# A change to a kernel

A Trainium2 kernel in raw Bass. Each change is traced through the code before it is run; then its result is given, and at the end why.

## The inputs

From the reference program:

~~~python
D_MODEL = 1024
BATCH = 1
SEQ = 256
DEPTH = 2
DEC_BATCH = 8
DEC_SEQ = 1
PAST_LEN = 2048
PAGE_SIZE = 128
D_MIX = D_MODEL
W_A = D_MIX // 2
RG_BLOCKS = 8
RG_BW = W_A // RG_BLOCKS
CONV_W = 4
RG_C = 8.0
W_B = D_MIX - W_A
HG_HEADS = 4
HG_DK = W_B // HG_HEADS
HG_DV = W_B // HG_HEADS
HK = HG_HEADS * HG_DK
HG_CHUNK = 64
D_IN = 2 * W_A + 2 * HK + 2 * W_B
D_FF = ((8 * D_MODEL // 3 + 255) // 256) * 256
N_EXPERTS = 8
TOP_K = 2
N_DENSE = (DEPTH + 1) // 2
N_MOE = DEPTH // 2
EPS = 1e-6
kernel_name = "hymba_style_rglru_hgrn2_moe_adaln_decode"
F32 = jnp.float32
_drawn_inputs = setup_inputs
def setup_inputs(seed: int = 0) -> dict:
    key = jax.random.key(seed)
    ks = iter(jax.random.split(key, 40))
    def nrm(shape, scale=1.0):
        return jax.random.normal(next(ks), shape, F32) * scale
    u = jax.random.uniform(next(ks), (DEPTH, W_A), F32, minval=0.9, maxval=0.999)
    s = u ** (1.0 / RG_C)
    rg_lambda = jnp.log(s) - jnp.log1p(-s)
    return {
        "x_prompt": nrm((BATCH, SEQ, D_MODEL)),
        "x_sample": nrm((DEC_BATCH, DEC_SEQ, D_MODEL)),
        "c_prompt": nrm((BATCH, D_MODEL)),
        "c_sample": nrm((DEC_BATCH, D_MODEL)),
        "state_rglru_h": nrm((DEPTH, DEC_BATCH, W_A)),
        "state_rglru_conv": nrm((DEPTH, DEC_BATCH, CONV_W - 1, W_A)),
        "state_hgrn": nrm((DEPTH, DEC_BATCH, HG_HEADS, HG_DK, HG_DV), 0.5),
        "mod_w": nrm((DEPTH, D_MODEL, 6 * D_MODEL), 0.5 * D_MODEL ** -0.5),
        "mod_b": nrm((DEPTH, 6 * D_MODEL), 0.02),
        "norm1_g": 1.0 + nrm((DEPTH, D_MODEL), 0.02),
        "norm2_g": 1.0 + nrm((DEPTH, D_MODEL), 0.02),
        "w_in": nrm((DEPTH, D_MODEL, D_IN), D_MODEL ** -0.5),
        "conv_w": nrm((DEPTH, CONV_W, W_A), CONV_W ** -0.5),
        "conv_b": nrm((DEPTH, W_A), 0.02),
        "rg_wa": nrm((DEPTH, RG_BLOCKS, RG_BW, RG_BW), RG_BW ** -0.5),
        "rg_ba": nrm((DEPTH, W_A), 0.02),
        "rg_wx": nrm((DEPTH, RG_BLOCKS, RG_BW, RG_BW), RG_BW ** -0.5),
        "rg_bx": nrm((DEPTH, W_A), 0.02),
        "rg_lambda": rg_lambda,
        "rg_out_g": 1.0 + nrm((DEPTH, W_A), 0.02),
        "hg_lb_logits": nrm((DEPTH, HK), 0.1),
        "hg_norm_g": 1.0 + nrm((DEPTH, W_B), 0.02),
        "w_out": nrm((DEPTH, D_MIX, D_MODEL), D_MIX ** -0.5),
        "ffn_w1": nrm((N_DENSE, D_MODEL, D_FF), D_MODEL ** -0.5),
        "ffn_w3": nrm((N_DENSE, D_MODEL, D_FF), D_MODEL ** -0.5),
        "ffn_w2": nrm((N_DENSE, D_FF, D_MODEL), D_FF ** -0.5),
        "router_w": nrm((N_MOE, D_MODEL, N_EXPERTS), D_MODEL ** -0.5),
        "moe_w1": nrm((N_MOE, N_EXPERTS, D_MODEL, D_FF), D_MODEL ** -0.5),
        "moe_w3": nrm((N_MOE, N_EXPERTS, D_MODEL, D_FF), D_MODEL ** -0.5),
        "moe_w2": nrm((N_MOE, N_EXPERTS, D_FF, D_MODEL), D_FF ** -0.5),
        "final_g": 1.0 + nrm((D_MODEL,), 0.02),
    }
def setup_inputs(seed=0):
    import zlib
    import numpy as np
    out = dict(_drawn_inputs(seed))
    spreads = {}
    factors = {'norm1_g': 2.754,
     'norm2_g': 4.389,
     'rg_ba': 8.0,
     'rg_bx': 6.847,
     'rg_out_g': 23.43,
     'hg_norm_g': 8.0,
     'final_g': 7.749}
    for name, (base, spread) in spreads.items():
        noise = np.random.default_rng([zlib.crc32(name.encode()), seed]).standard_normal(out[name].shape)
        drawn = base * np.exp(spread * noise) if base else spread * noise
        out[name] = __import__('jax').numpy.asarray(drawn.astype(out[name].dtype))
    for name, factor in factors.items():
        out[name] = (out[name] * factor).astype(out[name].dtype)
    return out
~~~

## The kernel

This version passes the check below. Parts that the changes do not touch are left out, as marked.

~~~python
import concourse.bass as bass
from concourse import mybir
from contextlib import ExitStack
D = 1024
T = 256
NS = 8
N = T + NS
P = 128
KC = D // P
L = 2
WA = 512
AC = WA // P
H = 4
# ... lines 14 to 19 left out
COND = 1 + NS
STRIP = 32
LOT = 128
# ... lines 23 to 27 left out
def trunk(nc, a, o):
# ... lines 29 to 35 left out
    with ctx:
        def sb(name, shape, dt=fp32):
            return ctx.enter_context(nc.sbuf_tensor(name, shape, dt))
        def sem(name):
            return ctx.enter_context(nc.semaphore(name))
# ... lines 41 to 51 left out
        AT = sb("AT", [P, 2, H, P])
        ATx = sb("ATx", [P, H, P])
        vtok = sb("vtok", [P, 2, H, P])
        S = sb("S", [P, NS * H, P])
        oT = sb("oT", [P, H, N])
# ... lines 57 to 65 left out
        ar = sb("ar", [P, 7 * H * N])
        mask = sb("mask", [P, LEVELS, P], mybir.dt.uint8)
        ident = sb("ident", [P, P])
        ones = sb("ones", [P, P])
        mean = {w: sb(f"mean{w}", [P, P]) for w in (D, WA, P)}
        before = sb("before", [P, P])
# ... lines 72 to 76 left out
        picks = sb("picks", [P, 4 * COND])
# ... lines 78 to 82 left out
        outc = sb("outc", [P, 80])
        outr = [sb(f"outr{l}", [80, P]) for l in range(L)]
# ... lines 85 to 128 left out
        ps = [ctx.enter_context(nc.psum_tensor(f"ps{i}", [P, 512], fp32)) for i in range(8)]
        TURNED = [ps[6][:, :]] * (NB - 1) + [ps[1][:, 256:512]]
        u = uT[:, :].rearrange("p (c n) -> p c n", n=N)
        XA, GA, QB, FB, IB, GB = (u[:, 4 * i:4 * i + 4, :] for i in range(6))
        prow = uT[:, 0:5 * P].rearrange("p (t c) -> p t c", c=P)
        xrow = uT[:, 1024:1024 + 3 * D].rearrange("p (t c) -> p t c", c=D)
        cond = cond_flat[:, 0:KC * COND].rearrange("p (k b) -> p k b", b=COND)
# ... lines 136 to 150 left out
        gate_hbm = nc.dram_tensor("gate_rows_hbm", [COND, D], fp32, kind="Internal").ap()
        rt = rt_flat[:, :].rearrange("p (n t e) -> p n t e", t=3, e=NE)
        W4 = H * N
        sqa = ar[:, 0:KC * N].rearrange("p (c n) -> p c n", n=N)
        squares = [yT, sqa, yT, sqa, yT]
        def lot(i):
            return ar[:, i * W4:(i + 1) * W4].rearrange("p (h n) -> p h n", n=N)
        xc, rg, ig, mu, g2 = (lot(i) for i in range(5))
        gt, ag = xc, rg
        yflat = yT[:, :, :].rearrange("p c n -> p (c n)")
        LD = [yflat[:, 1024 * i:1024 * (i + 1)] for i in range(2)]
# ... lines 162 to 167 stand in the diff
        chosen0 = ar[:, 3456:3840].rearrange("p (t j) -> p t j", j=LOT)
        fs = modA[:, :, :].rearrange("p c b -> p (c b)")[:, 0:H * NS].rearrange("p (h b) -> p h b", h=H)
        stmp = ar[:, 4224:4608].rearrange("p (t j) -> p t j", j=LOT)
        fsg, fac = ([ar[:, (FC + i + k) * N:(FC + i + k + 1) * N] for i in range(2)] for k in (0, 2))
        sfin = LW[0][:, 0:512]
        MODB, G1, G2 = 0, 96, 112
        CWW, CB, BA, BX, LAM, OG, LBL, HG, FG = 128, 160, 168, 176, 184, 192, 200, 208, 216
        CS, CP, SCV, SH = 256, 320, 384, 480
        IT = 4 * R
# ... lines 177 to 179 left out
        def mod_columns(n, count=1):
            bank = ps[5 if n % 4 == 3 else 6]
            return bank[:, 2 * COND * n:2 * COND * (n + count)].rearrange("p (c b) -> p c b", b=COND)
        four_rows = ps[7][:, 0:256]
        def four_columns(g):
            o_ = 256 + 8 * COND * (g % 2)
            return ps[COLUMN_BANK[g]][:, o_:o_ + 8 * COND]
        row_home = {"hT": modrow,
                    "vtok": vtok[:, 0].rearrange("p h e -> p (h e)").rearrange("p (i n) -> p i n", i=2),
                    "ar": ar[:, 7 * H * N - 512:].rearrange("p (i n) -> p i n", i=2)}
# ... lines 190 to 200 left out
        s_S = sem("sample_state_loaded")
# ... lines 202 to 215 left out
        s_rs = sem("rsqrt_ready")
# ... lines 217 to 236 left out
        s_gb = sem("gate_b_ready")
# ... lines 238 to 246 left out
        s_v = sem("vtok_ready")
        s_kx = sem("ke_exp")
        s_ke = sem("ke_ready")
        s_kp = sem("ke_transposed")
        s_keT = sem("keT_ready")
        s_sf = sem("final_state_psum")
        s_sfs = sem("final_state_ready")
        s_op = sem("o_psum")
        s_o = sem("o_evacuated")
# ... lines 256 to 262 stand in the diff
        s_y = sem("y_ready")
        s_wp = sem("w_out_psum")
        s_x1 = sem("residual_chunk")
        s_x = sem("x_updated")
        s_oc = sem("vector_outputs")
        s_ocp = sem("vector_outputs_transposed")
        s_or = sem("vector_output_rows")
        s_fhH = sem("h_hi")
        s_fhL = sem("h_lo")
# ... lines 272 to 327 left out
        s_st = sem("states_stored")
# ... lines 329 to 335 left out
        class Chain:
            def __init__(self, eng, s, base=0):
                self.eng, self.s, self.n, self.base = eng, s, 0, base
            def __call__(self, ins):
                self.n += 1
                ins.then_inc(self.s, 1)
# ... lines 342 to 453 left out
        def _(pool):
# ... lines 455 to 507 left out
            pool.dma_start(gate_p[:, :], gate_hbm[0:1, :].broadcast_to([P, D])).then_inc(s_gld, 16)
            pool.dma_start(gate_s[0:NS, :], gate_hbm[1:COND, :]).then_inc(s_gld, 16)
            pool.dma_start(fg_row[:, :], a["final_g"].unsqueeze(0).broadcast_to([P, D])).then_inc(s_gld, 16)
# ... lines 511 to 541 left out
        def _(pe):
            uses = iter(USE_ORDER)
            mm = nc.tensor.matmul
# ... lines 545 to 560 left out
            def turn_rows():
                n = mods[1]
                pe.wait_ge(s_mev, n + 1)
                if MOD_ORDER[n] % 4 == 3:
                    pe.wait_ge(s_rs, 1)
# ... lines 566 to 584 left out
            def project_four(g):
                w = [slab()[:, 0:2048].rearrange("p (k n) -> p k n", k=KC) for _ in range(4)]
                pe.wait_ge(s_mev, FIRST + 4 * g)
                for k in range(KC):
                    for j in range(4):
                        last = mm(four_rows[j * STRIP:(j + 1) * STRIP, :], cond_flat[:, k * COND:k * COND + STRIP],
                                  w[j][:, k, :], start=(k == 0), stop=(k == KC - 1))
                last.then_inc(used, 4)
# ... lines 593 to 662 left out
            def layer(l):
# ... lines 664 to 669 left out
                for j in range(early):
                    if j % 2 == 0:
                        first.append(slab()[:, 0:SLAB].rearrange("p (k n) -> p k n", k=KC))
                    for k in range(EARLY_CHUNKS):
                        pe.wait_ge(s_h, k + 1)
                        mm(ps[EARLY_BANKS[j]][:, 0:N], first[j // 2][:, k, j % 2 * P:(j % 2 + 1) * P], hT[:, k, :],
                           start=(k == 0), stop=False)
                for j in range(early):
                    for k in range(EARLY_CHUNKS, KC):
                        pe.wait_ge(s_h, k + 1)
                        last = mm(ps[EARLY_BANKS[j]][:, 0:N], first[j // 2][:, k, j % 2 * P:(j % 2 + 1) * P],
                                  hT[:, k, :], start=False, stop=(k == KC - 1))
                    last.then_inc(s_up if j % 2 == 0 else used, 1)
                for j in range(early, U):
# ... lines 684 to 689 left out
                    elif j == 2:
                        pe.wait_ge(s_mod, MODS_BEFORE_IN[l])
                    ms = slice(j % 2 * P, (j % 2 + 1) * P)
                    for k in range(KC):
                        if j == 0:
                            pe.wait_ge(s_h, KC * l + k + 1)
                        last = mm(ps[U_BANKS[j % 3]][:, 0:N], w[:, k, ms], hT[:, k, :],
# ... lines 697 to 700 left out
                    if j == 11 and j in FOUR_AFTER[l]:
                        level(l, LEVEL_AFTER[j])
                        project_four(FOUR_AFTER[l][j])
                        continue
                    if j in FOUR_AFTER[l]:
                        pe.wait_ge(s_tg, 8 * (l + 1))
                        project_four(FOUR_AFTER[l][j])
# ... lines 708 to 711 left out
                    if j in V_AFTER:
# ... lines 713 to 717 left out
                        for h in range(H):
                            last = nc.tensor.transpose(ps[7][:, h * P:(h + 1) * P],
                                                       IB[:, h, t * P:(t + 1) * P], ident[:])
# ... lines 721 to 723 left out
                for c in range(AC):
                    last = mm(ps[3][:, 0:N], mean[WA][:], g2[:, c, :], start=(c == 0), stop=(c == AC - 1))
                last.then_inc(s_ms, 1)
                pe.wait_ge(s_v, 2 * l + 2)
                for g in AT_STATE[l]:
                    project_four(g)
                pe.wait_ge(s_ke, l + 1)
                pe.wait_ge(s_lc, (LEVELS + 1) * l + 8)
                for t in range(2):
                    for h in range(H):
                        last = nc.tensor.transpose(ps[4 + t][:, h * P:(h + 1) * P], ke[:, h, t * P:(t + 1) * P],
                                                   ident[:])
                last.then_inc(s_kp, 1)
                pe.wait_ge(s_lc, (LEVELS + 1) * (l + 1))
                pe.wait_ge(s_u, U * (l + 1))
                for g in AT_STATE[l]:
                    turn_four(g)
                for h in range(H):
                    b = ps[h // 2]
                    w = h % 2 * T
                    mm(b[:, w:w + P], vtok[:, 0, h, :], AT[:, 0, h, :], start=True, stop=True)
# ... lines 745 to 786 stand in the diff
                    for m in range(2):
                        c = 2 * g + m
                        if c >= 4:
                            pe.wait_ge(s_x1, KC * l + c - 3)
                        for k in range(KC):
                            last = mm(ps[c % 4][:, 0:N], w[:, k, m * P:(m + 1) * P], yT[:, k, :],
# ... lines 793 to 799 stand in the diff
                        project_four(g)
            def products(out, x, xl, w, wl, start, stop):
                mm(out, x, w, start=start, stop=False)
                mm(out, x, wl, start=False, stop=False)
                return mm(out, xl, w, start=False, stop=stop)
            def dense():
                for d in range(FS):
                    slab()
                    pe.wait_ge(s_fwL, d + 1)
# ... lines 809 to 844 left out
            def keep_busy(bank, count):
                for _ in range(count):
                    mm(bank[:, 0:N], mean[D][:], xT[:, 0, :], start=True, stop=True)
            def turn_tokens(t):
                for q in range(2):
                    for c in range(4):
                        last = nc.tensor.transpose(ps[2 + 2 * t + q][0:ROWS[t], c * P:(c + 1) * P],
                                                   hT[:, 4 * q + c, t * P:t * P + ROWS[t]], ident[:])
                    last.then_inc(s_htp, 1)
            def route():
                pe.wait_ge(s_rtr, 16)
                pe.wait_ge(s_mod, 1 + FOURS)
                pe.wait_ge(s_or, L)
                keep_busy(ps[4], BUSY[0])
                pe.wait_ge(s_lgz, 1)
                for k in range(KC):
                    pe.wait_ge(s_h, 2 * KC + k + 1)
                    for t in range(3):
                        last = mm(ps[LOGITS[t]][0:ROWS[t], 0:NE], hT[:, k, t * P:t * P + ROWS[t]],
# ... lines 864 to 869 left out
                for t in range(3):
                    o_ = ps[0][0:ROWS[t], t * NE:(t + 1) * NE]
                    for s in range(t):
                        mm(o_, ones[:, 0:ROWS[t]], m[:, s, :], start=(s == 0), stop=False)
                    mm(o_, before[0:ROWS[t], 0:ROWS[t]], m[0:ROWS[t], t, :], start=(t == 0), stop=True)
                for t in range(3):
                    last = mm(ps[0][:, 3 * NE:4 * NE], ones[0:ROWS[t], :], m[0:ROWS[t], t, :],
# ... lines 877 to 993 left out
        def _(act_):
            A = nc.scalar.activation
# ... lines 996 to 999 left out
            A(par[:, CS:CS + 64 + KC], ps[0][:, 0:64 + KC], ACT.Copy).then_inc(s_craw, 1)
# ... lines 1001 to 1022 left out
            def mod_row(count):
                for n in range(rowed[0], rowed[0] + count):
                    act_.wait_ge(used, USED["mod", MOD_ORDER[n]])
                    A(row_home["vtok"][:, n % 2, :], mod_rows(n), ACT.Copy).then_inc(s_mev, 1)
                rowed[0] += count
            def copy_rows(groups):
                for g in groups:
                    act_.wait_ge(used, USED["mod", FIRST + 4 * g + 3])
                    A(four_row(g), four_rows, ACT.Copy).then_inc(s_mev, 4)
# ... lines 1032 to 1034 left out
            A(par[:, 384:640], ps[1][:, 256:512], ACT.Copy).then_inc(s_par, 1)
            for c in range(KC):
                act_.wait_ge(s_xTp, c + 1)
                A(xT[:, c, :], ps[2 + c % 4][:, 0:N], ACT.Copy).then_inc(s_xT, 1)
# ... lines 1039 to 1047 left out
            rsqrt(rs[:, :], ps[NORM_BANK[0]][:, 0:N]).then_inc(s_rs, 1)
# ... lines 1049 to 1056 left out
            def layer(l):
                if l:
                    act_.wait_ge(s_ms, 3 * l + 1)
                    rsqrt(rs[:, :], ps[NORM_BANK[2 * l]][:, 0:N]).then_inc(s_rs, 1)
                copy_rows(BEFORE_IN[l][:1])
                add_shift(l, 0)
                copy_rows(BEFORE_IN[l][1:])
                def store_states(l, i):
                    act_.dma_start(o["new_S_sample"][l, 2 * i:2 * i + 2].rearrange("b h d e -> d (b h) e"),
                                   S[:, 2 * i * H:(2 * i + 2) * H, :]).then_inc(s_st if i < 2 else s_st2, 16)
# ... lines 1067 to 1069 left out
                for j in range(U):
# ... lines 1071 to 1076 left out
                    if grp == 0:
                        ch(A(u[:, m, T:N], bank[:, T:N], ACT.Copy))
                        A(xaP[:, m, CW - 1:], bank[:, 0:T], ACT.Copy).then_inc(s_u, 1)
                    else:
                        A(u[:, 4 * grp + m, :], bank[:, 0:N], ACT.Copy).then_inc(s_u, 1)
                    if j in FOUR_AFTER[l]:
                        copy_rows((FOUR_AFTER[l][j],))
                    if j == 3:
                        act_.wait_ge(s_u, U * l + 4)
                        A(FB, FB, ACT.Exp, scale=-1.0).then_inc(s_fe, 1)
                        nc.scalar.preload_act_table_set("natural_log")
                    if j == 6:
                        act_.wait_ge(s_f, l + 1)
                        A(oT[:, :, 0:T], oT[:, :, 0:T], ACT.Ln)
                        A(bT[:, :, :], bT[:, :, :], ACT.Ln, scale=2.0 ** 66).then_inc(s_lnf, 1)
                        nc.scalar.preload_act_table_set("exp_and_others")
                    if j == 7:
                        act_.wait_ge(s_u, U * l + 8)
                        A(g2, QB, ACT.Tanh, scale=0.5).then_inc(s_tq, 1)
                    if j == 8:
                        act_.dma_start(S[:, :, :], a["state_hgrn"][l].rearrange("b h d e -> d (b h) e"))\
                            .then_inc(s_S, 16)
# ... lines 1099 to 1105 left out
                    if j == GATES_AFTER + 1:
# ... lines 1107 to 1109 left out
                        for c in range(AC):
                            ins = A(ag[:, c, :], rg[:, c, :], ACT.Exp, scale=coef[:, l, c:c + 1])
                        ch(ins)
# ... lines 1113 to 1122 left out
                    if j in V_AFTER:
                        t = V_AFTER[j]
                        act_.wait_ge(s_vp, 2 * l + t + 1)
                        A(vtok[:, t, :, :], ps[7][:, :].rearrange("p (h e) -> p h e", h=H), ACT.Copy)\
                            .then_inc(s_v, 1)
                    if j == KE_AFTER:
                        act_.wait_ge(s_b, l + 1)
                        for h in range(H):
                            ins = A(ke[:, h, :], bT[:, h, :], ACT.Exp, scale=-1.0, bias=bT[:, h, T - 1:T])
                        ins.then_inc(s_kx, 1)
                nc.scalar.preload_act_table_set(LN_EXP)
                act_.wait_ge(s_ms, 3 * l + 2)
                rsqrt(rs[:, :], ps[3][:, 0:N]).then_inc(s_rs, 1)
                copy_rows(AT_STATE[l])
                act_.wait_ge(s_kp, l + 1)
                ch(A(keT[:, 0], ps[4][:, :].rearrange("p (h e) -> p h e", h=H), ACT.Copy))
# ... lines 1139 to 1178 stand in the diff
                    act_.wait_ge(s_st, 3 * 16)
                    ffn_slab(0)
                for c in range(KC):
                    act_.wait_ge(s_x1, KC * l + c + 1)
                    square(2 * l + 1, c)
                    if l == 0 and c == SECOND_SLAB:
                        act_.wait_ge(s_st2, 2 * 16)
                        ffn_slab(1)
                if l:
                    act_.wait_ge(s_st, 3 * 16 * L)
# ... lines 1189 to 1192 left out
                rsqrt(rs[:, :], ps[NORM_BANK[2 * l + 1]][:, 0:N]).then_inc(s_rs, 1)
                if l:
                    add_shift(1, 1)
            def vector_stores(l):
                act_.wait_ge(s_or, l + 1)
                for dst, r0, n_ in (
# ... lines 1199 to 1201 left out
                    act_.dma_start(dst, outr[l][r0:r0 + n_, :]).then_inc(s_out, 16)
                    outs[0] += 1
                for b in range(NS):
                    act_.dma_start(o["new_conv_sample"][l, b, CW - 2].rearrange("(c p) -> c p", p=P),
                                   outr[l][48 + 4 * b:52 + 4 * b, :]).then_inc(s_out, 16)
# ... lines 1207 to 1211 left out
            def LN_OUT(h):
                return ar[:, h * N:(h + 1) * N]
            def ffn_slab(d):
                s_, loads, width = FFN_SLOT[d]
                act_.wait_ge(full[s_], 16 * loads)
                if d >= 2:
                    act_.wait_ge(used, FFN + d - 1)
                A(wH[d % 2][:, 0:width], ring[:, s_, 0:width], ACT.Copy).then_inc(s_fwH, 1)
            layer(0)
            act_.wait_ge(s_hs, 1)
            A(fhH[:, :, T:N], hT[:, :, T:N], ACT.Copy).then_inc(s_fhH, 1)
# ... lines 1223 to 1225 left out
            copy_rows(BEFORE_FFN)
            for d in range(2, FS):
                ffn_slab(d)
# ... lines 1229 to 1232 left out
                if d == 15:
                    act_.wait_ge(s_h2z, 1)
                    act_.dma_start(y_hbm[(NE - 1) * LOT:, :].rearrange("(p r) (h d) -> p (r h) d", p=P, h=2),
                                   zero_rows[:, :].unsqueeze(1).broadcast_to([P, 2 * (MAXLOTS + 2 - NE), 512]))\
# ... lines 1237 to 1242 left out
                if d % 2 == 0 and 4 <= d <= 2 * G + 2:
                    g = d // 2 - 2
                    for m in range(2):
                        act_.wait_ge(s_fa, 2 * g + m + 1)
                        A(faH[:, 2 * g + m, :], fac[m], ACT.Copy).then_inc(s_faH, 1)
# ... lines 1248 to 1261 left out
            for n in range(6):
                t, q = divmod(n, 2)
                act_.wait_ge(s_htp, n + 1)
                A(h2H[0:ROWS[t], t, q * 512:(q + 1) * 512], ps[2 + n][0:ROWS[t], :], ACT.Copy).then_inc(s_htk, 1)
# ... lines 1266 to 1270 left out
            def pick():
                for q in range(2):
                    act_.wait_ge(s_gth, q + 1)
                    A(picked[:, q * 512:(q + 1) * 512], ps[2 * q][:, :], ACT.Copy).then_inc(s_pk, 1)
# ... lines 1275 to 1278 left out
            def outputs(n, constant):
# ... lines 1280 to 1282 left out
                for m in range(2):
                    A(yrows[:, m * 512:(m + 1) * 512], ps[4 + m][:, :], ACT.Copy, scale=w).then_inc(s_yt, 1)
# ... lines 1285 to 1288 left out
            def rows_out(n):
# ... lines 1290 to 1292 left out
                A(dst[:, q * 512:(q + 1) * 512], ps[7][0:dst.shape[0], :], ACT.Copy).then_inc(s_xtr, 1)
            def lot_act(i, first, constant=True, final=False):
                slot = slots(act_, i)
                for t in range(first, LS):
# ... lines 1297 to 1307 left out
                    if first and t - 4 in ROWS_AT and ROWS_AT[t - 4] == 7:
                        act_.wait_ge(s_xtr, 8)
                        act_.dma_start(gate_hbm[:, :], gate_p[0:COND, :]).then_inc(s_gst, 16)
# ... lines 1311 to 1350 left out
            for n, t in enumerate(FINAL_ORDER):
# ... lines 1352 to 1356 left out
                A(r, r, ACT.Exp, scale=-0.5).then_inc(s_rs, 1)
            act_.wait_ge(s_rs, 3 * L + 3)
            act_.wait_ge(s_xg, 1)
            A(xr[:, 1, 0:512], xr[:, 1, 0:512], ACT.Copy, scale=rs_row[:, 1:2]).then_inc(s_fr, 1)
            act_.wait_ge(s_xg, 2)
            A(x8[0:NS, :], x8[0:NS, :], ACT.Copy, scale=rs_row[0:NS, 2:3]).then_inc(s_fr, 1)
# ... lines 1363 to 1367 left out
            act_.wait_ge(s_st, 3 * 16 * L)
            act_.wait_ge(s_st2, 2 * 16 * L)
        @block.vector
        def _(dve):
            V = nc.vector
            ch = Chain(dve, c_dve)
            tt, ts, stt = V.tensor_tensor, V.tensor_scalar, V.scalar_tensor_tensor
            V.memset(ar[:, 1024:1536 + P], 1.0).then_inc(s_warm, 1)
# ... lines 1376 to 1428 left out
            def first_modulate(c0, c1):
# ... lines 1430 to 1433 left out
                dve.wait_ge(s_rs, 1)
                ch(tt(hs, xT[:, c, T:N], rs[:, T:N].unsqueeze(1).broadcast_to([P, c1 - c0, NS]), ALU.mult))
                ch(tt(hs, hs, modA[:, c, 1:COND], ALU.mult))
                tt(hs, hs, modT[:, 0, c, 1:COND], ALU.add).then_inc(s_hs0, 1)
# ... lines 1438 to 1449 left out
            def mod_four(g):
                n = FIRST + 4 * g
                dve.wait_ge(s_mtr, n + 4)
                out = modF[:, 2 * n:2 * n + 8, :].rearrange("p (s two) b -> p s two b", two=2)
                src = four_columns(g).rearrange("p (c j b) -> p c j b", c=2, b=COND)
                bias = par[:, MODB + 2 * n:MODB + 2 * n + 8].rearrange("p (s two) -> p s two", two=2)
                for c in range(2):
                    ins = tt(out[:, :, c, :], src[:, c], wide(bias[:, :, c], COND), ALU.add)
                ins.then_inc(s_mod, 1)
# ... lines 1459 to 1462 left out
            def modulate(l, which, gcol, feed=False):
# ... lines 1464 to 1468 left out
                dve.wait_ge(s_rs, 3 * l + (1 if which == 0 else 3))
# ... lines 1470 to 1472 left out
                tt(hs, hs, shf[:, :, 1:COND], ALU.add).then_inc(s_hs, 1)
# ... lines 1474 to 1483 left out
            def residual(l, part, c, bank):
                gate = modT[:, l, (3 * part + 2) * KC + c, :]
                tmp = sm[:, 11, c % 2 * NS:(c % 2 + 1) * NS]
                tt(tmp, bank[:, T:N], gate[:, 1:COND], ALU.mult).then_inc(c_dve, 1)
# ... lines 1488 to 1491 left out
            def layer(l):
# ... lines 1493 to 1501 left out
                for h in range(H):
                    ins = ts(FB[:, h, :], FB[:, h, :], omlb[:, l, h:h + 1], lb[:, l, h:h + 1], ALU.mult, ALU.add)
# ... lines 1504 to 1506 left out
                ts(bT[:, :, :], FB[:, :, 0:T], 2.0 ** -60, None, ALU.min).then_inc(s_f, 1)
# ... lines 1508 to 1511 left out
                for h in range(H):
                    ins = V.tensor_tensor_scan(bT[:, h, :], ones[:, 0:1].broadcast_to([P, T]), oT[:, h, 0:T],
                                               0.0, ALU.mult, ALU.add)
                ins.then_inc(s_b, 1)
# ... lines 1516 to 1525 left out
                def take(v):
# ... lines 1527 to 1533 left out
                    for t in range(2):
                        ins = V.copy_predicated(AT[:, t], mask[:, v, :].unsqueeze(1).broadcast_to([P, H, P]),
                                                ps[2 + 2 * (v % 2) + t][:, :].rearrange("p (h t) -> p h t", h=H))
                    ins.then_inc(s_lc, 1)
                def level(v):
# ... lines 1539 to 1545 left out
                    for h in range(H):
# ... lines 1547 to 1549 left out
                        ins = tt(w4[:, h, :, 0, :], d4[:, h, :, 0, :], ks[:, :, 0, :], ALU.mult)
                    ins.then_inc(s_lw, 1)
# ... lines 1552 to 1564 left out
                ch(stt(QB, g2, 1.0, QB, ALU.add, ALU.mult))
                ts(QB, QB, 0.5, None, ALU.mult).then_inc(s_lw, 1)
# ... lines 1567 to 1574 left out
                for j in range(CW):
# ... lines 1576 to 1579 left out
                    ins = tt(xs, tmp, other, ALU.add)
                    if j < CW - 1:
                        ch(ins)
                ins.then_inc(s_xc, 1)
                if l:
                    dve.wait_ge(s_or, l)
                oc = outc[:, :]
                V.tensor_copy(oc[:, 36:48].rearrange("p (j c) -> p c j", c=AC), xaP[:, :, T:T + 3])
                V.tensor_copy(oc[:, 48:80].rearrange("p (b c) -> p c b", c=AC), XA[:, :, T:N])
                level(2)
                if 11 in FOUR_AFTER[l]:
                    mod_four(FOUR_AFTER[l][11])
# ... lines 1592 to 1599 left out
                ch(V.memset(ag[:, :, 0:1], 0.0))
                ch(V.memset(mu[:, :, 0:1], 1.0))
                ch(stt(ig, ig, 0.5, mu, ALU.mult, ALU.mult))
                hh = mu
                for c in range(AC):
                    ins = V.tensor_tensor_scan(hh[:, c, 0:T], ag[:, c, 0:T], ig[:, c, 0:T], 0.0,
                                               ALU.mult, ALU.add)
                ch(ins)
# ... lines 1608 to 1610 left out
                V.tensor_copy(oc[:, 0:4], hh[:, :, T - 1])
                V.tensor_copy(oc[:, 4:36].rearrange("p (b c) -> p c b", c=AC), hh[:, :, T:N]).then_inc(s_oc, 1)
# ... lines 1613 to 1616 left out
                level(5)
                level(6)
                if 17 in FOUR_AFTER[l]:
                    mod_four(FOUR_AFTER[l][17])
                dve.wait_ge(s_tge, l + 1)
                ch(stt(gt, gt, 1.0, GA, ALU.add, ALU.mult))
                ch(stt(gt, gt, 0.5, hh, ALU.mult, ALU.mult))
                tt(g2, gt, gt, ALU.mult).then_inc(s_zs, 1)
                level(7)
                level(8)
# ... lines 1627 to 1632 stand in the diff
                        par[:, OG + 4 * l + c:OG + 4 * l + c + 1], rs[:, :], ALU.mult, ALU.mult)
                dve.wait_ge(s_tgb, l + 1)
                ins = stt(GB, oT[:, :, :], 1.0, GB, ALU.add, ALU.mult)
                ins.then_inc(s_gb, 1)
                dve.wait_ge(s_gb, l + 1)
                for h in range(H):
                    ts(GB[:, h, :], GB[:, h, :], 0.5, par[:, HG + 4 * l + h:HG + 4 * l + h + 1],
# ... lines 1640 to 1666 stand in the diff
                        dve.wait_ge(used, W_OUT[l] + c // 2 + 1)
                    if c >= 2:
                        dve.wait_ge(s_x1, KC * l + c - 1)
                    ins = residual(l, 0, c, ps[c % 4])
                    ins.then_inc(s_x1, 1)
                    if c > 1:
                        sum_squares(2 * l + 1, c - 1)
                dve.wait_ge(s_x1, KC * (l + 1))
                if l:
                    V.memset(rt[:, :, :, :], 0.0).then_inc(c_dve, 1)
                    ch.n += 1
                    V.memset(ps[0][:, 0:4 * NE], 0.0).then_inc(s_lgz, 1)
                modulate(l, 1, G2, feed=(l == 0))
            def ffn_slab(d):
                s_, _, width = FFN_SLOT[d]
                dve.wait_ge(s_fwH, d + 1)
                tt(wL[d % 2][:, 0:width], ring[:, s_, 0:width], wH[d % 2][:, 0:width].bitcast(fp32),
                   ALU.subtract).then_inc(s_fwL, 1)
# ... lines 1685 to 1695 left out
            for g in BEFORE_FFN:
                mod_four(g)
            for d in range(2, FS):
                ffn_slab(d)
# ... lines 1700 to 1725 left out
            io24 = io8.unsqueeze(1).broadcast_to([P, 3, NE])
# ... lines 1727 to 1731 left out
            for t in range(3):
                ch(V.tensor_copy(LG[0:ROWS[t], t, :], ps[LOGITS[t]][0:ROWS[t], 0:NE]))
            for t in range(3):
                ch(V.max(TOP[:, t, :], LG[:, t, :]))
                ch(V.max_index(ridx[:, t, :], TOP[:, t, :], LG[:, t, :]))
            ch(V.tensor_copy(T0, ridx[:, :, :]))
            tt(OH0, io24, T0[:, :, 0:1].broadcast_to([P, 3, NE]), ALU.is_equal)
            ch(tt(OH1, io24, T0[:, :, 1:2].broadcast_to([P, 3, NE]), ALU.is_equal))
# ... lines 1740 to 1764 left out
            def choice(step):
                for t in range(3):
                    W0, S1 = chosen0[:, t, :], stmp[:, t, :]
                    if step == 0:
                        ts(W0, iota[:, 0:LOT], gsl[:, t, 0:1], None, ALU.is_equal)
                        ins = ts(S1, iota[:, 0:LOT], gsl[:, t, 1:2], None, ALU.is_equal)
                    else:
                        ins = tt(sel[:, t, :], W0, S1, ALU.add)
# ... lines 1773 to 1792 left out
            def table(step):
                if step == 0:
                    V.tensor_copy(yrows[0:NS, :], h2H[LOW_ROW:LOW_ROW + NS, 2, :].bitcast(fp32)).then_inc(s_tbl, 1)
# ... lines 1796 to 1804 left out
                elif step == 1:
# ... lines 1806 to 1813 left out
                    for t in range(3):
                        for j in range(2):
                            ins = ts(slot_hit[:, j, t, :], iota[:, 0:LOT], slot_in[:, t, j:j + 1], None, ALU.is_equal)
                    ins.then_inc(s_tbl, 1)
                elif step == 2:
                    dve.wait_ge(s_xtp, 1)
                    ch(V.tensor_copy(tb[:, 0:2 * MAXLOTS], ps[7][:, 0:2 * MAXLOTS]))
                    V.tensor_copy(tok_idx, tok_of).then_inc(s_tbl, 1)
# ... lines 1822 to 1828 left out
                else:
# ... lines 1830 to 1835 left out
                    if i == MAXLOTS - NE - 1:
                        V.tensor_copy(tab[:, 1:1 + MAXLOTS - NE], sm[:, 15, 0:MAXLOTS - NE]).then_inc(s_tab, 1)
# ... lines 1838 to 1848 left out
            def lot_dve(i, first, final=False):
                for t in range(first, LS):
# ... lines 1851 to 1875 left out
                    if final and t == PLACE_AT:
                        dve.wait_ge(s_lst, 1)
                        for k in range(3):
                            ins = ts(placed[:, k * P:(k + 1) * P], iota[:, :], float(P * k), last_tok, ALU.add, ALU.is_equal)
                        ins.then_inc(s_plc, 1)
# ... lines 1881 to 1906 left out
            for t, q in ((0, 0), (0, 1), (1, 1)):
                dve.wait_ge(s_rs, 3 * L + 2 + t)
# ... lines 1909 to 1923 left out
AT_SQUARES = ((3,), ())
AT_ROOTS = ((4,), (9,))
# ... lines 1926 to 1951 left out
    use = list(load)
# ... lines 1953 to 2009 left out
def kernel(**inputs):
# ... lines 2011 to 2014 left out
    arrays, ins, outs = {}, {}, {}
    for name in _INS:
        x = np.ascontiguousarray(inputs[name])
        arrays[f"in_{name}"] = x
        ins[name] = nc.dram_tensor(f"in_{name}", x.shape, mybir.dt.from_np(x.dtype), kind="ExternalInput").ap()
    for name, shape in _OUTS:
        outs[name] = nc.dram_tensor(f"out_{name}", shape, mybir.dt.float32, kind="ExternalOutput").ap()
# ... lines 2022 to 2024 left out
~~~

## The check

Each version is built for the chip and then run in the instruction-level simulator with its race detector on. The run must end, and the outputs must be finite and agree with the reference within bounds. A version can fail by a data race, a semaphore race, a deadlock, NaN or inf, wrong values, a read of memory that it has not written, or a refusal by the build. The simulator fills memory that was never written with NaN and refuses most reads of bytes that still belong to an earlier tile.

## Change 1, to the kernel above

~~~diff
--- before.py
+++ after.py
@@ -162,6 +162,10 @@
         LW = [ar[:, 5 * W4 + 1024 * i:5 * W4 + 1024 * (i + 1)] for i in range(2)]
         keT = LW[1].rearrange("p (t h d) -> p t h d", t=2, h=H)
         ke = oT[:, :, :].rearrange("p h n -> p (h n)")[:, 0:1024].rearrange("p (h t) -> p h t", h=H)
+        orow = ar[:, W4:W4 + 1024].rearrange("p (r n) -> p r n", r=2)
+        qk = ar[:, W4 + 1024:W4 + 1024 + H * NS]
+        vqk = ar[:, W4 + 1024 + H * NS:W4 + 1024 + 2 * H * NS]
+        qf = yflat[:, 2048:2048 + H * (NS - 1) + STRIP]
         vbk = [ar[:, 2 * W4 + 512 * i:2 * W4 + 512 * (i + 1)].rearrange("p (g e) -> p g e", e=P) for i in range(2)]
         hgH, hgL = (x[:, :].rearrange("p (c j) -> p c j", j=LOT) for x in (hH, hL))
         sg, ac = ar[:, 2048:2560], ar[:, 2560:3072]
@@ -256,7 +260,11 @@
         s_vb = sem("v_broadcast")
         s_vbd = sem("v_broadcast_used")
         s_vk = sem("v_times_k")
+        s_qf = sem("sample_q_times_f")
+        s_sr = sem("sample_rows_psum")
+        s_sre = sem("sample_rows_copied")
         s_osp = sem("o_sample_psum")
+        s_osd = sem("o_sample_ready")
         s_os = sem("o_squared")
         s_oms = sem("o_mean_square")
         s_ors = sem("o_rsqrt")
@@ -745,42 +753,60 @@
                     mm(b[:, w + P:w + T], vtok[:, 0, h, :], ATx[:, h, :], start=True, stop=False)
                     last = mm(b[:, w + P:w + T], vtok[:, 1, h, :], AT[:, 1, h, :], start=False, stop=True)
                 last.then_inc(s_op, 1)
+                pe.wait_ge(s_S, 16 * (l + 1))
+                pe.wait_ge(s_qf, l + 1)
+                pe.wait_ge(s_rs, 3 * l + 2)
+                for r in range(2):
+                    for k in range(4):
+                        b = 4 * r + k
+                        last = mm(ps[2 + r][k * STRIP:(k + 1) * STRIP, :], qf[:, H * b:H * b + STRIP],
+                                  S[:, H * b:H * (b + 1), :].rearrange("p h e -> p (h e)"), start=True, stop=True)
+                    last.then_inc(s_sr, 1)
                 pe.wait_ge(s_keT, l + 1)
                 for h in range(H):
                     for t in range(2):
                         last = mm(ps[5][:, h * P:(h + 1) * P], keT[:, t, h, :], vtok[:, t, h, :],
                                   start=(t == 0), stop=(t == 1))
                 last.then_inc(s_sf, 1)
-                pe.wait_ge(s_rs, 3 * l + 2)
-                for b in range(NS + 2):
-                    if b < NS:
-                        if b >= 2:
-                            pe.wait_ge(s_vk, NS * l + b - 1)
-                        for h in range(H):
-                            last = mm(ps[2 + b % 2][:, h * P:(h + 1) * P],
-                                      IB[:, h, T + b:T + b + 1].broadcast_to([P, P]), ident[:],
-                                      start=True, stop=True)
-                        last.then_inc(s_vb, 1)
-                    if b >= 2:
-                        pe.wait_ge(s_vbd, NS * l + b - 1)
-                        for h in range(H):
-                            c = h * NS + b - 2
-                            last = mm(ps[4][:, c:c + 1], S[:, (b - 2) * H + h, :],
-                                      QB[:, h, T + b - 2:T + b - 1], start=True, stop=True)
+                pe.wait_ge(s_oc, l + 1)
+                nc.tensor.transpose(ps[4][0:80, 256:256 + P], outc[:, :], ident[:]).then_inc(s_ocp, 1)
+                mm(ps[4][:, 32:32 + H * NS], ones[:, :], qk, start=True, stop=True)
+                for r in range(2):
+                    pe.wait_ge(s_sre, 2 * l + r + 1)
+                    for h in range(H):
+                        last = mm(ps[4][:, 8 * h + 4 * r:8 * h + 4 * r + 4], orow[:, r, h * P:(h + 1) * P],
+                                  picks[:, :].rearrange("p (s c) -> p c s", c=COND)[:, h, :], start=True, stop=True)
                 last.then_inc(s_osp, 1)
-                for g in AT_SQUARES[l]:
-                    project_four(g)
+                def spread_v(b):
+                    if b == 0:
+                        pe.wait_ge(s_sfs, l + 1)
+                    elif b == 1:
+                        pe.wait_ge(s_osd, l + 1)
+                        pe.wait_ge(s_or, l + 1)
+                    else:
+                        pe.wait_ge(s_vk, NS * l + b - 1)
+                    for h in range(H):
+                        ins = nc.tensor.transpose(ps[5 - b % 2][:, h * P:(h + 1) * P],
+                                                  IB[:, h, T + b:T + b + 1].broadcast_to([P, P]), ident[:])
+                    ins.then_inc(s_vb, 1)
+                spread_v(0)
+                spread_v(1)
                 pe.wait_ge(s_os, l + 1)
                 for h in range(H):
                     last = mm(ps[h][:, 0:N], mean[P][:], yT[:, AC + h, :], start=True, stop=True)
                 last.then_inc(s_oms, 1)
                 for g in AT_SQUARES[l]:
+                    project_four(g)
+                spread_v(2)
+                spread_v(3)
+                for g in AT_SQUARES[l]:
                     turn_four(g)
                 for g in AT_ROOTS[l]:
                     project_four(g)
+                spread_v(4)
+                for g in AT_ROOTS[l]:
                     turn_four(g)
-                pe.wait_ge(s_oc, l + 1)
-                nc.tensor.transpose(ps[4][0:80, 0:P], outc[:, :], ident[:]).then_inc(s_ocp, 1)
+                spread_v(5)
                 pe.wait_ge(s_y, l + 1)
                 for g in range(4):
                     w = slab()[:, 0:2048].rearrange("p (k n) -> p k n", k=KC)
@@ -793,7 +819,11 @@
                                       start=(k == 0), stop=(k == KC - 1))
                         if m == 0:
                             last.then_inc(s_wp, 1)
+                            if g == 0:
+                                spread_v(6)
+                                spread_v(7)
                     last.then_inc(used, 1)
+                pe.wait_ge(s_vk, NS * (l + 1))
                 mean_square(2 * l + 1)
                 if l == 0:
                     for g in BEFORE_FFN:
@@ -1139,40 +1169,47 @@
                 A(keT[:, 1], ps[5][:, :].rearrange("p (h e) -> p h e", h=H), ACT.Copy).then_inc(s_keT, 1)
                 act_.wait_ge(s_u, U * (l + 1))
                 A(oT[:, :, :], GB, ACT.Tanh, scale=0.5).then_inc(s_tgb, 1)
+                act_.wait_ge(s_oc, l + 1)
+                for r in range(2):
+                    act_.wait_ge(s_sr, 2 * l + r + 1)
+                    A(orow[:, r], ps[2 + r][:, :], ACT.Copy).then_inc(s_sre, 1)
                 act_.wait_ge(s_sf, l + 1)
                 A(sfin, ps[5][:, :], ACT.Copy).then_inc(s_sfs, 1)
-                act_.wait_ge(s_sfs, l + 1)
-                act_.dma_start(o["new_S_prompt"][l, 0].rearrange("h d e -> d h e"),
-                               sfin.rearrange("p (h e) -> p h e", h=H)).then_inc(s_st, 16)
+                act_.wait_ge(s_ocp, l + 1)
+                A(outr[l][:, :], ps[4][0:80, 256:256 + P], ACT.Copy).then_inc(s_or, 1)
                 act_.wait_ge(s_op, l + 1)
-                for b in range(NS):
+                act_.wait_ge(s_gb, l + 1)
+                A(oT[:, 0:2, 0:T], ps[0][:, :].rearrange("p (h t) -> p h t", h=2), ACT.Copy)
+                A(oT[:, 2:4, 0:T], ps[1][:, :].rearrange("p (h t) -> p h t", h=2), ACT.Copy)
+                def scale_v(b):
                     act_.wait_ge(s_vb, NS * l + b + 1)
                     if b >= 2:
                         act_.wait_ge(s_vbd, NS * l + b - 1)
                     for h in range(H):
-                        ins = A(vbk[b % 2][:, h, :], ps[2 + b % 2][:, h * P:(h + 1) * P], ACT.Copy,
+                        ins = A(vbk[b % 2][:, h, :], ps[5 - b % 2][:, h * P:(h + 1) * P], ACT.Copy,
                                 scale=FB[:, h, T + b:T + b + 1])
                     ins.then_inc(s_vk, 1)
-                    if b == 0:
-                        act_.wait_ge(s_gb, l + 1)
-                        A(oT[:, 0:2, 0:T], ps[0][:, :].rearrange("p (h t) -> p h t", h=2), ACT.Copy)
-                        A(oT[:, 2:4, 0:T], ps[1][:, :].rearrange("p (h t) -> p h t", h=2), ACT.Copy)
                     if b % 2 and b > 1:
                         store_states(l, b // 2 - 1)
-                act_.wait_ge(s_osp, l + 1)
-                ch(A(oT[:, :, T:N], ps[4][:, 0:H * NS].rearrange("p (h b) -> p h b", h=H), ACT.Copy))
+                act_.wait_ge(s_osd, l + 1)
                 A(yT[:, AC:, :], oT[:, :, :], ACT.Square).then_inc(s_os, 1)
-                copy_rows(AT_SQUARES[l])
-                act_.wait_ge(s_vbd, NS * (l + 1))
-                store_states(l, NS // 2 - 1)
+                scale_v(0)
+                act_.wait_ge(s_sfs, l + 1)
+                act_.dma_start(o["new_S_prompt"][l, 0].rearrange("h d e -> d h e"),
+                               sfin.rearrange("p (h e) -> p h e", h=H)).then_inc(s_st, 16)
                 nc.scalar.preload_act_table_set(LN_EXP)
                 act_.wait_ge(s_oms, l + 1)
                 for h in range(H):
                     ch(A(LN_OUT(h), ps[h][:, 0:N], ACT.Ln, bias=eps[:, 0:1]))
                 A(ar[:, 0:W4], ar[:, 0:W4], ACT.Exp, scale=-0.5).then_inc(s_ors, 1)
+                copy_rows(AT_SQUARES[l])
+                for b in range(1, 4):
+                    scale_v(b)
                 copy_rows(AT_ROOTS[l])
-                act_.wait_ge(s_ocp, l + 1)
-                A(outr[l][:, :], ps[4][0:80, 0:P], ACT.Copy).then_inc(s_or, 1)
+                for b in range(4, NS):
+                    scale_v(b)
+                act_.wait_ge(s_vbd, NS * (l + 1))
+                store_states(l, NS // 2 - 1)
                 if l:
                     vector_stores(l)
                 if l == 0:
@@ -1627,6 +1664,9 @@
                 take(LEVELS)
                 dve.wait_ge(s_kx, l + 1)
                 tt(ke, ke, FB[:, :, 0:T], ALU.mult).then_inc(s_ke, 1)
+                V.memset(qf[:, H * NS:], 0.0)
+                tt(qf[:, 0:H * NS].rearrange("p (b h) -> p h b", h=H), QB[:, :, T:N], fs, ALU.mult)
+                tt(qk.rearrange("p (h b) -> p h b", h=H), QB[:, :, T:N], FB[:, :, T:N], ALU.mult).then_inc(s_qf, 1)
                 dve.wait_ge(s_rs, 3 * l + 2)
                 for c in range(AC):
                     stt(yT[:, c, :], gt[:, c, :],
@@ -1640,27 +1680,40 @@
                        ALU.mult, ALU.mult)
                 for g in AT_STATE[l]:
                     mod_four(g)
-                dve.wait_ge(s_S, 16 * (l + 1))
-                for b in range(NS):
+                dve.wait_ge(s_osp, l + 1)
+                ch(tt(vqk.rearrange("p (h b) -> p h b", h=H), ps[4][:, 32:32 + H * NS].rearrange("p (h b) -> p h b", h=H),
+                      IB[:, :, T:N], ALU.mult))
+                tt(oT[:, :, T:N], ps[4][:, 0:H * NS].rearrange("p (h b) -> p h b", h=H),
+                   vqk.rearrange("p (h b) -> p h b", h=H), ALU.add).then_inc(s_osd, 1)
+                def new_state(b):
                     dve.wait_ge(s_vk, NS * l + b + 1)
                     for h in range(H):
                         i = b * H + h
                         ins = stt(S[:, i, :], S[:, i, :], fs[:, h, b:b + 1], vbk[b % 2][:, h, :], ALU.mult, ALU.add)
                     ins.then_inc(s_vbd, 1)
-                for g in AT_SQUARES[l]:
-                    mod_four(g)
+                new_state(0)
                 dve.wait_ge(s_ors, l + 1)
                 ch(tt(yT[:, AC:, :], oT[:, :, :], ar[:, 0:W4].rearrange("p (h n) -> p h n", n=N), ALU.mult))
                 tt(yT[:, AC:, :], yT[:, AC:, :], GB, ALU.mult).then_inc(s_y, 1)
+                for b in range(1, 4):
+                    new_state(b)
+                for g in AT_SQUARES[l]:
+                    mod_four(g)
+                new_state(4)
+                new_state(5)
                 for g in AT_ROOTS[l]:
                     mod_four(g)
                 dve.wait_ge(s_mod, MODS_NEEDED[l][2])
                 if l == 0:
                     dve.wait_ge(s_y, 1)
-                    ffn_slab(0)
                 for c in range(KC):
                     if l == 0 and c == SECOND_SLAB + 2:
                         ffn_slab(1)
+                    if c == 1:
+                        new_state(6)
+                        new_state(7)
+                        if l == 0:
+                            ffn_slab(0)
                     if c % 2 == 0:
                         dve.wait_ge(s_wp, 4 * l + c // 2 + 1)
                     else:
~~~

### Trace

1. The diff by hunk.
 - Views: `orow` (ar columns W4..W4+1024), `qk`, `vqk` (32 columns each after it), `qf` (yflat 2048..2108).
 - Semaphores: s_qf, s_sr, s_sre, s_osd.
 - PE: q·S as row matmuls into ps[2], ps[3]; outc transpose moved to ps[4][0:80, 256:384]; qk sums and picks into ps[4]; v spread as transposes into ps[5 - b % 2]; six further spread positions.
 - ACT: orow copies, outr copy moved early, `scale_v`, stores moved.
 - DVE: qf, qk, vqk, oT sample columns, `new_state` spread around w_out.

2. Sizes. N=264, W4=1056. orow is 1056..2080, qk 2080..2112, vqk 2112..2144. vbk begins at 2*W4=2112: vbk[0] is 2112..2624, vbk[1] 2624..3136. So vqk shares its columns with vbk[0]. Does `scale_v(0)` write vbk[0] before DVE finishes reading vqk? ACT runs `act_.wait_ge(s_osd, l + 1)`, the Square, then scale_v(0). The s_osd increment is on the tt that reads vqk, so the read is complete. In the next layer, vqk is written after s_osp of that layer, and the last new_state is earlier on DVE with s_vbd waited by ACT. Closed.

3. orow lies in lot 1 (1056..2112), which is rg/ag; qk spans 2080..2112, also lot 1. `gt, ag = xc, rg`: gt is lot 0, ag lot 1. ag's last reader is before s_oc on DVE; ACT waits `s_oc` before writing orow. qk is written by DVE much later than its own scan, with chained ops between. The ACT Exp writing `ag` was chained through ch on ACT. mu is lot 3, g2 lot 4, LW starts 5*W4. Lot 2 (ig), under vbk and vqk, was last read before s_oc on DVE too. Closed.

4. LN_OUT writes ar[:, 0:1056], lot 0, read by gt's stt into yT before s_y. ACT writes it after s_oms, which follows s_os, then s_osd, which follows the DVE stt in program order and completion of later waited results; the old order was alike except through s_gb. s_gb is also waited now earlier. Closed.

5. qf is yflat 2048..2108. yT chunk c covers 264c: 2048 falls in chunk 7 (1848..2112), i.e. yT[:, 7, 200:260]. Writers: V.memset 2080..2108, tt 2048..2080. Who else uses yT chunks 4..7? LD = yflat 0..2048, level data, not 2048 on. `squares` uses yT for mean squares earlier. ACT Square writes yT[:, AC:, :] after s_osd, after s_osp, after PE's q·S matmuls in order, which read qf. PE's s_osp increments on a later matmul, and matmuls complete in program order. Closed. Is the memset synchronised with PE? s_qf is incremented by the third DVE op on the same queue; FIFO completion covers the memset.

6. qf slices: `qf[:, H * b:H * b + STRIP]`, b up to 7: 28..60; width H*7+32=60. In range. Rows of the strip: M=32, row j = q column 4b+j for (b, h). Output strip k row j, columns (h, e): sum over d of qf(b', h') S(b, h, e). Row h (j=h) column block h is wanted. picks selects: `picks[:, ...]"p (s c) -> p c s"[:, h, :]`, giving rows 32s + h as s=0..3? picks width 4*COND=36, s=4, c=9; picks[p, s, c] equals 1 where p = 32s + c by its use in turning strips of condition rows. With h as c, out column s = orow[32s+h, h*P+e] = o(b=4r+s, h)[e]. The output 8h+4r..+4 is column (h, b). Correct. All finite elsewhere: rows j beyond H mix other samples' q with finite S; the padding is zero for b=7. Zero-weighted rows give zero. The values are f·q·S; qf holds q*fs.

7. fs: f for samples, saved in modA columns; written at lines left out. `par`-like use by new_state with `fs[:, h, b:b+1]` in the old code shows fs is valid at that point; the tt at `QB * fs` comes somewhat earlier on DVE. Where is fs written? The alias is modA, which is unread until `modulate(l,1)`. Why does FB hold something else? vbk scaling uses FB as the k value and ke uses FB too, so FB = 1-f at samples and fs = f, copied before FB was altered. FB was altered well before ke, which multiplies by FB. So fs exists by then. o = q·(f S + k v) = qf·S + (q·k) v. Matches, provided QB is final there: level 0 ops end with `ts(QB, QB, 0.5...)`. Closed.

8. Layout of tt: `qf[:, 0:32].rearrange("p (b h) -> p h b")` against QB[:, :, T:N] (h, b). Good. qk in (h b); sum over partitions through `ones[:, :]` gives ps[4][:, 32:64] broadcast to all rows. vqk = that times IB(v) at partition e. Good: one PSUM input per instruction in both tts.

9. PSUM bank 4: ke transposes went to ps[4], read by ACT into keT[:,0], then s_keT. PE waits s_keT before ps[4] writes. AT_STATE four columns use COLUMN_BANK unseen; those are read under mod_four before `s_osp` wait on DVE. turn_four(g) for AT_STATE precedes; if its bank were 4, the columns start at 256 and would meet the ps[4][256:384] transpose. COLUMN_BANK's line is left out; AT_STATE's groups were likewise followed by ps[5] sf and ps[4] writes in the old code. Transposes clear bits only.

10. Bank sharing: the outc transpose into ps[4] signals s_ocp, and ACT reads ps[4][0:80, 256:384] after s_ocp while PE keeps writing ps[4] with the qk matmul and picks matmuls. Do they overlap? PE: s_ocp, qk matmul at once, then wait s_sre. ACT: orow copies (s_sre), then waits s_sf, sfin copy, then waits s_ocp and reads ps[4]. The r=1 picks matmuls are released by s_sre at r=1, which ACT issues before the sfin copy. Nothing orders the picks matmuls or the qk matmul before ACT's outr read: s_ocp is incremented by the transpose, earlier than them. The sfin copy of 512 columns lies between, but it is no ordering. So ACT may read bank 4, quadrants 0 to 2, while PE writes it with the eight short matmuls.

11. Is some wait hidden that orders them? ACT before the read: `act_.wait_ge(s_sf, l + 1)` (earlier PE), `s_ocp`. None covers s_osp. Conversely PE does not wait s_or before the picks; in `layer` it waits s_or only in spread_v(1). Likewise DVE reads ps[4][:, 0:64] after s_osp while ACT may still be reading ps[4][0:80, 256:384]: no wait of DVE on s_or of layer l there. DVE's two tts follow s_osp, ACT's read follows s_ocp; both bank 4, two engines. The Trainium skill's PSUM page states that any two engines on one bank × quadrant collide, disjoint columns and read with read included.

12. How likely in time? ACT after s_sre r=1: wait s_sf, sfin copy ~172+512 cycles, about 570 ns, then outr copy of 128 columns, about 250 ns. PE after s_sre r=1: four fp32 matmuls of N=4, each with a 128-column weight load; fp32 takes several passes, maybe 100 to 250 ns each. They finish perhaps near ACT's sfin copy; then DVE's tts run at 120+32 cycles each, about 160 ns each plus semaphore latency. DVE's pair may fall just beside ACT's read. Whether the checker judges by order or by simulated time and whole bank or bytes is not printed; by bytes, columns 256..384 and 0..64 are disjoint.

13. Other accesses. ps[2], ps[3] rows written by q·S: old readers are take(LEVELS), with s_lc = (LEVELS+1)*(l+1) waited, and `s_rs 3l+2` for ps[3]. Good. ps[5] spread_v(0) waits s_sfs. spread_v(1) on ps[4] waits s_osd and s_or. Spread b≥2 waits s_vk of b-2: count NS*l+b-1. Good. The transpose of a [P,P] broadcast IB column gives row form on all partitions: out[i, j] = in[j, i] = v[j]; correct.

14. Deadlock. w_out g=0 m=0, then spread_v(6) waits s_vk 5 (b=4): ACT scale_v(4) needs s_vbd 3, DVE new_state(2), before c loop. new_state(6) sits at c==1, after residual c=0 needing s_wp only. PE c≥4 waits s_x1 c-3=1, residual 0. ACT scale_v(7) needs vbd 6, new_state(5). Spread_v(7) needs vk 6, scale_v(5) needing new_state(3). ffn_slab(0) on ACT waits s_st 48: S_prompt plus two stores, i=0,1; fine. mod_four for AT_SQUARES needs turn_four after spread_v(3): needs vk(1), vbd none. AT_ROOTS project waits s_mev from copy_rows after scale_v(3), needing new_state(1). Fine.

15. DVE `s_os`/s_y: vbk and orow against wL or hidden ar users cannot be told. `ps[5]` versus four_columns in 3 AT groups depends on COLUMN_BANK, left out; spread_v interleaves with turn_four. PE's `slab` order is kept: AT_SQUARES, AT_ROOTS, then w_out; project order retains.

16. Weighing: arithmetic, waits and counts close. The one unclosed access is bank 4 between ACT's outr read and PE's picks or DVE's reads, disjoint in columns but the same bank and quadrants, with no semaphore between. That forecasts a bank conflict as the first failure, though a checker working by bytes or by simulated time could let it through.

Verdict before the run: it fails with a data race (chance of passing: 45 in 100).

### Result

The version failed with a data race.

~~~text
PsumBankConflict: PSUM bank conflict (core 0): Activation READ(ps4) and the earlier PE WRITE(ps4) both use PSUM bank 4, partitions 0-31, and nothing orders them: the earlier instruction is PE instruction #549 and engine Activation is only synchronized with PE instructions through #540.
Prior Instruction I-1752 :  PE Matmult out=[dt.float32@ps4_set+28:[[512, 128], [1, 4]]] in=[dt.float32@picks_set+3:[[36, 128], [9, 4]], dt.float32@ar_set+1952:[[7392, 128], [1, 128]]] start_tensor_calc=True stop_tensor_calc=True tile_size=(128, 128) tile_position=(0, 0)  update:S[o_sample_psum]++1
Current Instruction I-6532 : ACT Activation wait:S[vector_outputs_transposed]>=1 out=[dt.float32@outr0_set:[[128, 80], [1, 128]]] in=[dt.float32@ps4_set+256:[[512, 80], [1, 128]], 0, 1, 0] func=ActivationFunctionType.Copy  update:S[vector_output_rows]++1
~~~

## Trying a fix

Steps 10 and 11: ACT's `outr` copy, released by `vector_outputs_transposed`, reads ps4+256 unordered with the last picks matmul, ps4+28 (h=3, r=1), PE #549 against #540. Waiting on `s_osd` orders it after that write and both DVE reads, closing step 11's second pair too.

~~~diff
--- before.py
+++ after.py
@@ -1176,6 +1176,4 @@
                 act_.wait_ge(s_sf, l + 1)
                 A(sfin, ps[5][:, :], ACT.Copy).then_inc(s_sfs, 1)
-                act_.wait_ge(s_ocp, l + 1)
-                A(outr[l][:, :], ps[4][0:80, 256:256 + P], ACT.Copy).then_inc(s_or, 1)
                 act_.wait_ge(s_op, l + 1)
                 act_.wait_ge(s_gb, l + 1)
@@ -1193,4 +1191,6 @@
                         store_states(l, b // 2 - 1)
                 act_.wait_ge(s_osd, l + 1)
+                act_.wait_ge(s_ocp, l + 1)
+                A(outr[l][:, :], ps[4][0:80, 256:256 + P], ACT.Copy).then_inc(s_or, 1)
                 A(yT[:, AC:, :], oT[:, :, :], ACT.Square).then_inc(s_os, 1)
                 scale_v(0)
~~~

The copy now follows `s_osd`, hence all picks writes and both DVE reads, and `spread_v(1)` still waits on `s_or` before PE writes bank 4 again. DVE needs no `s_or` of this layer before `s_osd`, so no cycle arises, and no count changes. What remains is a fault hidden behind this one: `turn_four` between the spreads may share bank 5 through the left-out `COLUMN_BANK`, or the moved `ffn_slab(0)` may meet an unseen alias. Passing is somewhat more likely than not. Chance of passing: 66 in 100.

The patched version failed with a data race.

~~~text
RaceCondition: Single-core race (core 0)
READ(oT) without proper synchronization with prior op WRITE(oT) which is Activation instruction #128, but this READ is only synchronized with Activation instructions through #126.
Prior Instruction I-6533 : ACT Activation wait:S[gate_b_ready]>=1 out=[dt.float32@oT_set:[[1056, 128], [264, 2], [1, 256]]] in=[dt.float32@ps0_set:[[512, 128], [1, 512]], 0, 1, 0] func=ActivationFunctionType.Copy 
Current Instruction I-6538 : ACT Activation out=[dt.float32@yT_set+1056:[[2112, 128], [1, 1056]]] in=[dt.float32@oT_set:[[1056, 128], [1, 1056]], 0, 1, 0] func=ActivationFunctionType.Square  update:S[o_squared]++1
~~~

### A second try, on top of the first

The first try's bank conflict is gone; a fault it hid now shows. I-6538, ACT's `Square` of all of `oT`, reads `oT[:, 0:2, 0:T]`, written by I-6533, ACT #128, while ACT has awaited its own work only through #126. Neither of the two copies out of ps[0] and ps[1] carries an increment; `s_osd` reports only the DVE write of `oT[:, :, T:N]`. Program order on one engine does not make the read safe. Before the change, `ch(A(oT[:, :, T:N], ...))` followed both copies and its chained wait likely covered them; `ch`'s body is partly left out. Change 1 removed it. A repair has to make ACT await the later copy, whose completion covers the earlier one; chaining that copy does so before the `Square` and restores the removed chain count.

~~~diff
--- before.py
+++ after.py
@@ -1179,5 +1179,5 @@
                 act_.wait_ge(s_gb, l + 1)
                 A(oT[:, 0:2, 0:T], ps[0][:, :].rearrange("p (h t) -> p h t", h=2), ACT.Copy)
-                A(oT[:, 2:4, 0:T], ps[1][:, :].rearrange("p (h t) -> p h t", h=2), ACT.Copy)
+                ch(A(oT[:, 2:4, 0:T], ps[1][:, :].rearrange("p (h t) -> p h t", h=2), ACT.Copy))
                 def scale_v(b):
                     act_.wait_ge(s_vb, NS * l + b + 1)
~~~

The chained copy is the last writer of the prompt columns, so its completion covers both copies, and `s_osd` covers the sample columns; the whole input of `Square` is then ordered. The wait depends only on ACT's own copy, so no deadlock arises, and the chain count per layer returns to its former value. The risk left is a later hidden fault: `COLUMN_BANK` against the spreads in banks 4 and 5, or the moved `ffn_slab(0)`. Chance of passing: 70 in 100.

The patched version passed the check.

The last run confirms both cures together in the simulator; it was not run on a chip. The move orders ACT's `outr` copy after the bank's PE writes and DVE reads, and gives up its early place. A PE wait on `s_or` before the `qk` matmul would keep it early; that was not run. That `ch`'s wait once covered the copies was a guess at left-out lines.

## Why change 1 failed

The deciding rule is in the Trainium skill's PSUM page: accesses by two engines to one bank and quadrant must be kept apart, whatever their columns.

Before the change the `outc` transpose was PE's last write to bank 4 in the attention part. It came after `pe.wait_ge(s_os, l + 1)`, so ACT had already read the sample columns, and no later write to the bank stood beside ACT's read.

The second fault has its own rule: an engine that reads what it has just written must wait for that write's completion, as the VectorE page of the Trainium skill says of same-engine read-after-write. In that page's measurements one intervening Vector instruction also removed the stale read, so the run shows a missing order, not that a chip would return stale data here.

On trn2 a collision in time raises an error and corrupts reads, so the chip is exposed; timing there was not run.

The trace in hindsight. The forecast was right. Steps 10 and 11 decided it: `s_ocp` precedes the `qk` and picks matmuls and no ACT wait covers `s_osp`.

The result settles step 12's doubt: the check works on bank and partitions, not bytes, and asks for an order.

Step 4's order holds: ACT awaits `s_gb` and `s_osd`, both DVE increments later than the stt, before `LN_OUT`.

Steps 9 and 15 rested on the left-out `COLUMN_BANK`, step 7 on the left-out writer of `fs`, and step 12's durations were a guess.

Step 11's second pair, DVE's reads of `ps[4]` beside ACT's read, was unordered too; the patched version orders it through `s_osd`.

Step 14 is false on AT_ROOTS. `project_four(g)` waits for `s_mev` at `FIRST + 4 * g`, which counts the groups before g; for group 4 that is reached by `copy_rows(AT_SQUARES[l])`, before `scale_v(1)`. The `copy_rows(AT_ROOTS[l])` after `scale_v(3)` itself waits for that projection through `used`, so the projection cannot wait for it. No deadlock follows.

Step 16 is false in saying that only bank 4 was open. The trace never asked what orders ACT's `Square` after ACT's own two copies into `oT`, although the diff removes the `ch` that stood between them. The first try's run refused exactly that.

To carry over. When new matmuls are put into spare columns of a PSUM bank that another engine is about to read, check that every such write to that bank and quadrant is ordered either before the read or after it; a wait for the write that the reader consumes does not order the later ones. Check the accesses of a third engine to that bank and quadrant in the same way. When a chained instruction is removed, check which earlier writes of the same engine its wait also covered.
